# A change to a kernel

A Trainium2 kernel in raw Bass. Each change is traced through the code before it is run; then its result is given, and at the end why.

## The inputs

From the reference program:

~~~python
D_MODEL = 1024
BATCH = 1
SEQ = 512
DEPTH = 2
CHUNK = 64
N_MIXERS = 2
N_A = (DEPTH + 1) // 2
N_B = DEPTH // 2
D_RNN = D_MODEL
RG_BLOCKS = 4
RG_BW = D_RNN // RG_BLOCKS
CONV_W = 4
RG_C = 8.0
SB_HEADS = 16
SB_HEAD_DIM = D_MODEL // SB_HEADS
Q_BLOCK = 128
D_FF = int(math.ceil(8 * D_MODEL / 3 / 256) * 256)
RMS_EPS = 1e-6
DEPTH_2 = 1
GRID_W = 64
HEAD_DIM = 64
NA_HEADS = 8
NA_KH_MAX = 8
NA_KW = 16
NA_QBLK = 16
NA_BAND = 2 * NA_KW
NA_W = NA_HEADS * HEAD_DIM
GQA_HEADS = 8
GQA_KV_HEADS = 2
GQA_QBLK = 128
ROPE_THETA = 10000.0
GQA_Q_W = GQA_HEADS * HEAD_DIM
GQA_KV_W = GQA_KV_HEADS * HEAD_DIM
MEM_TOKENS = 256
MEM_HEADS = 4
MEM_HEAD_DIM = 128
MEM_W = MEM_HEADS * MEM_HEAD_DIM
N_BRANCH = 3
BRANCH_WIDTH = 512
GATE_W = N_BRANCH * D_MODEL
IN_W = 3 * NA_W + GQA_Q_W + 2 * GQA_KV_W + MEM_W + GATE_W
N_EXPERTS = 16
EC_CAPACITY_FACTOR = 2
D_FF_EXPERT = 1024
LN_EPS = 1e-5
DN_ALPHA = (2 * DEPTH_2) ** 0.25
DN_BETA = (8 * DEPTH_2) ** -0.25
NEG_INF = -1e30
def setup_inputs(seed=0):
    out = dict(first_inputs(seed))
    for name, value in second_inputs(seed + 1).items():
        if name != "x":
            out[name + "_2"] = value
    return out
def setup_inputs(seed=0):
    import zlib
    import numpy as np
    out = dict(_drawn_inputs(seed))
    spreads = {}
    factors = {'norm_mix_g': 2.92,
     'a_b_r': 8.0,
     'a_b_i': 8.0,
     'b_gate_2': 8.0,
     'na_rpb_2': 29.273,
     'gqa_q_gain_2': 8.0,
     'gqa_k_gain_2': 8.0,
     'ln2_b_2': 2.75}
    for name, (base, spread) in spreads.items():
        noise = np.random.default_rng([zlib.crc32(name.encode()), seed]).standard_normal(out[name].shape)
        drawn = base * np.exp(spread * noise) if base else spread * noise
        out[name] = __import__('jax').numpy.asarray(drawn.astype(out[name].dtype))
    for name, factor in factors.items():
        out[name] = (out[name] * factor).astype(out[name].dtype)
    return out
~~~

## The kernel

This version passes the check below. Parts that the changes do not touch are left out, as marked.

~~~python
import math
from collections import namedtuple
from contextlib import ExitStack
import numpy as np
import concourse.bass as bass
from concourse import mybir
F = mybir.dt.float32
R = mybir.dt.float32r
B16 = mybir.dt.bfloat16
ALU = mybir.AluOpType
ACT = mybir.ActivationFunctionType
AX = mybir.AxisListType
T = 512
D = 1024
DC = 8
FF = 2816
FH = 11
ALPHA = 2.0 ** 0.25
RMS_EPS = 1e-6
LN_EPS = 1e-5
NRAW = 6
NLATE = 4
NSPL = 3
AHEAD = 2
NE = 16
CAP = 64
NEARLY = 10
NRING = 16
SPARE = ((4, 23), (0, 39), (1, 39))
NBACK = 4
NGATE = 5
NWARM = 21
VEC = {}
# ... lines 34 to 39 left out
NVEC = _at
CST = {}
# ... lines 42 to 46 left out
NCST = _at
NORMS = (("gmix", 0), ("gffn", 0), ("gmix", 8), ("gffn", 8), ("gfin", 0))
OFF = (0, 512, 1024, 896)
WID = (512, 384, 256, 128)
BAND = (0, 8, 24, 32)
class Signal:
    def __init__(self, sem, known, step=1):
        self.sem, self.known, self.step, self.n, self.at = sem, known, step, 0, {}
    def did(self, *event):
        self.n += self.step
        self.at[event] = self.n
        return self.sem, self.step
    def also(self, *event):
        self.at[event] = self.n
    def __call__(self, *event):
        return self.sem, self.known[event] if self.known is not None else 1
# ... lines 63 to 65 left out
    def __init__(self):
        self.steps, self.units, self.groups = [], [], {}
        self.bank, self.before = {}, {}
        self.free, self.freed = list(range(8)), {}
        self.rounded = set()
    def add(self, *step):
        self.steps.append(step)
    def claim(self, *key):
        b = self.free.pop(0)
        self.bank[key], self.before[key] = b, self.freed.get(b)
    def release(self, key, signal, *event):
        b = self.bank[key]
        assert b not in self.free
        self.freed[b] = (signal, event)
        self.free.append(b)
    def only(self, *which):
        self.free = list(which)
    def unit(self, name, idx, tiles):
        self.units.append((name, idx, tiles))
        return len(self.units) - 1
    def group(self, key, units, rhs, fresh=False, n=T, k0=0):
        parts = [u if isinstance(u, Part) else Part(self.unit(*u), 0, u[2], True) for u in units]
        self.groups[key] = Group(parts, sum(p.tiles for p in parts), n, rhs, fresh, k0)
        self.claim(*key)
    def tiles(self, key, k0, k1):
        g, k = self.groups[key], 0
        for p in g.units:
            a, b = max(k, k0), min(k + p.tiles, k1)
            if a < b:
                if a == k and p.first == 0:
                    self.add("split_low" if p.u + AHEAD in self.rounded else "split", p.u + AHEAD)
                self.add("mm", key, a, b)
            k += p.tiles
    def lin(self, key, units, rhs, fresh=False, n=T, k0=0):
        self.group(key, units, rhs, fresh, n, k0)
        self.tiles(key, 0, self.groups[key].total)
    def lin_steps(self, key, units, rhs, done, fresh=False, n=T, size=4):
        self.group(key, units, rhs, fresh, n)
        total = self.groups[key].total
        for k in range(0, total, size):
            self.tiles(key, k, min(k + size, total))
            if k + size >= total:
                done()
            yield
    def last(self, key):
        return "g", *key
def step(gen, n=1):
    for _ in range(n):
        if gen is not None:
            next(gen, None)
def finish(gen):
    for _ in gen:
        pass
def rglru_order(o):
    def x(c):
        o.lin(("x", c), [("win", (8 + c,), 8)], "h")
    def x_scaled(c):
        o.add("x_scaled", c)
        o.release(("x", c), "scaled", "x", c)
    def gates(n):
        u = len(o.units)
        o.units.append(("wri", (n,), 8))
        o.add("split", u + AHEAD)
        for p in range(2):
            for w in range(2):
                o.claim("ri", n, p, w)
        o.add("gates", n, u)
    def sigmoid(n, p, w):
        o.add("sigmoid", n, p, w)
        o.release(("ri", n, p, w), "gate", "ri", n, p, w)
    def sigmoids(n):
        for p in range(2):
            for w in range(2):
                sigmoid(n, p, w)
    def gt(c):
        o.lin(("gt", c), [("win", (c,), 8)], "h")
    def gelu_in(c):
        o.add("gelu_in", c // 2, c % 2)
        o.release(("gt", c), "scaled", "gt", c)
    def scan(n):
        o.add("gelu", n)
        o.add("scan", n)
    def out(c, last):
        key = ("out", 0, c, "last") if last else ("out", 0, c)
        add_x(o, key, c)
        if last or c > 3:
            o.add("high", 1, c)
            o.add("low", 1, c)
# ... lines 154 to 228 left out
    def out_part(c):
        o.lin(("out", 0, c), [("wout", (c, slice(None), slice(0, 6)), 6)], "y", fresh=c == 0)
# ... lines 231 to 261 left out
def rest(o, n):
    o.claim("rs", n)
    o.add("rest", n)
    o.release(("rs", n), "root", "rs", n)
def add_x(o, key, c, mul=1.0):
    o.add("add_x", key, c, mul)
    o.release(key, "xup", *key)
# ... lines 269 to 293 left out
                def done(c=c, i=i):
                    if c == 0 and i == 0:
                        o.bank[("rs", 2)], o.before[("rs", 2)] = 0, at[0]
                        o.add("rest", 2)
                        at[0] = ("root", ("rs", 2))
                    o.add("qkv", c, i)
                    o.release(("qkv", c, i), "scaled", "qkv", c, i)
# ... lines 301 to 307 left out
            def done(c=c):
                add_x(o, ("out", 1, c), c)
# ... lines 310 to 316 left out
    def natural(c):
        o.claim("vn", c)
        o.add("vn", c)
        o.release(("vn", c), "turned", "vn", c)
    def values(c):
        o.claim("val", c)
        o.add("values", c)
        o.add("heads", c)
        o.release(("val", c), "lo", "o", c)
# ... lines 326 to 350 left out
    def halves():
        while added:
            c = added.pop(0)
            o.add("high", 3, c)
            o.add("low", 3, c)
# ... lines 356 to 383 left out
    def claim_out(*key):
        b = 6 + oring[0] % 2
        oring[0] += 1
        o.bank[key], o.before[key] = b, obank[b]
    def release_out(key, signal, *event):
        obank[o.bank[key]] = (signal, event)
    def natural(key):
        o.claim(*key)
        o.add("natural", key)
        o.release(key, "turned", *key)
    def gate(g, d, size=4):
        def done():
            o.add("gate2", g, d)
            o.release(("gate", g, d), "scaled", "gate", g, d)
        gates.add((g, d))
        yield from o.lin_steps(("gate", g, d), [("w2", (22 + 8 * g + d,), 8)], "h", done, size=size)
    def branch(g, d, size=4):
        def done():
            o.add("branch", g, d)
            o.release(("br", g, d), "gated", "br", g, d)
        if (g, d) not in gates:
            yield from gate(g, d, size)
        yield from o.lin_steps(("br", g, d), [("wbr", (g, d), 4)], ("yp", g), done, fresh=d == 0, size=size)
    def branches(g, size=4):
        for d in range(DC):
            yield from branch(g, d, size)
    def mem_query(h):
        def done():
            if h == 0:
                rest(o, 4)
                o.claim("floor")
                o.add("floor")
                o.release(("floor",), "roped", "floor")
            started[0] = h
            o.add("qm", h)
            o.release(("qm", h), "scaled", "qm", h)
        yield from o.lin_steps(("qm", h), [("w2", (18 + h,), 8)], "h", done, fresh=h == 0)
# ... lines 421 to 444 left out
        def done():
            if name == "k":
                o.add("rope_a", name)
                o.release(("rope", name), "scaled", "rope", name)
            else:
                o.add("query", name)
                o.release(("rope", name), "sq", "rope", name)
                o.add("exchange", name)
# ... lines 453 to 492 left out
        def score(u, k):
            key = ("ms", h, u)
            o.claim(*key)
            o.add("mem_score", h, u, k)
            o.release(key, "prob", *key)
        def turn(u, k):
            key = ("mt", h, u)
            o.claim(*key)
            o.add("mem_turn", h, u, k)
            o.release(key, "turn", *key)
            def values():
                claim_out("mo", h)
                o.add("mem_values", h)
                release_out(("mo", h), "lo", "b", 8 + h)
            return values if u == 3 else None
        return {"n": 4, "there": lambda: started[0] >= h, "score": score, "turn": turn}
    def values_gq():
        def done():
            o.add("vg")
            o.release(("vg",), "scaled", "vg")
        yield from o.lin_steps(("vg",), [("w2", (17,), 8)], "h", done)
        natural(("vgn",))
# ... lines 515 to 534 left out
        def score(u, k):
            for y in range(2):
                o.claim("gs", c, u, y)
            o.add("gqa_score", c, u)
            for y in range(2):
                o.release(("gs", c, u, y), "prob", "gs", c, u, y)
# ... lines 541 to 546 left out
            def values():
                if u == 1:
                    claim_out("go", c)
                o.add("gqa_values", c, u)
                if u == 3:
                    release_out(("go", c), "lo", "b", 4 + c)
# ... lines 553 to 557 left out
                def done(name=name):
                    o.add(name, c)
                    o.release((name, c), "scaled", name, c)
# ... lines 561 to 570 left out
        def score(u, k):
            for y in range(2):
                o.claim("ns", c, u, y)
            o.add("na_score", c, u)
            for y in range(2):
                o.release(("ns", c, u, y), "masked", "ns", c, u, y)
# ... lines 577 to 584 left out
            def values():
                if u == 0:
                    claim_out("no", c)
                o.add("na_values", c, u)
                if u == 3:
                    release_out(("no", c), "lo", "b", c)
# ... lines 591 to 593 left out
    def gqa_work():
        br = branches(2, 2)
        for c in range(1, 4):
            q = rope(f"q{c}", 12 + c, 2)
            for w in "qqqqbbqbbqbb" if c == 1 else "qqqqbbqbbqbbbb":
                step(q if w == "q" else br)
                yield
        yield from br
        yield from na_pairs[0]["qkv"]()
    def na_work():
        br = branches(1, 2)
        for c in range(1, 4):
            q = na_pairs[c]["qkv"]()
            for w in "qqqqqqqqqqqqbbbbqqbbbbbbbb":
                step(q if w == "q" else br)
                yield
        yield from br
        for d in range(2):
            yield from gate(0, d, 2)
# ... lines 613 to 625 left out
    for tb in range(4):
# ... lines 627 to 636 left out
def experts_order(o, us):
# ... lines 638 to 652 left out
    def turned(tb):
        def run():
            for h in range(2):
                o.claim("xt", tb, h)
            o.add("x_turn", tb)
            o.release(("xt", tb, 0), "xnat", tb)
            o.release(("xt", tb, 1), "route", "xt", tb)
        return run
# ... lines 661 to 671 left out
    for tb in range(3):
# ... lines 673 to 706 left out
    def gather(q, d):
        o.claim("ga", q, d)
        o.add("gather", q, d)
        o.release(("ga", q, d), "xs", q, d)
    def scatter(i, *tbs):
        for tb in tbs:
            for h in range(2):
                o.claim("sc", i, tb, h)
                o.add("scatter", i, tb, h)
                o.release(("sc", i, tb, h), "xup", "sc", i, tb, h)
    def back(c):
        if c == 0:
            o.add("ident")
        if c:
            o.claim("xb", c - 1)
            o.add("back_turn", c - 1)
            o.release(("xb", c - 1), "xup", "back", c - 1)
        if c < DC:
            o.claim("xr", c)
            o.add("back", c)
            o.release(("xr", c), "back", c)
    def carry(tb, *halves):
        for h in halves:
            o.claim("fin", tb, h)
            o.add("carry", tb, h)
# ... lines 732 to 776 left out
        def y_out(n):
            o.add("y_out", i, n)
            o.release(("y", i, n), "lo", "y2", i, n)
# ... lines 780 to 792 left out
    def scattered(h, *tbs):
        for tb in tbs:
            o.add("scatter", 7, tb, h)
    o.add("down", 7, 0)
    carry(2, 1)
    o.add("down", 7, 1)
    o.add("down_half", 0, 0)
    o.add("down_half", 0, 1)
    y_out(0)
    o.add("down_half", 1, 0)
    scattered(0, 0, 1, 2)
    for tb in range(3):
        o.add("stat", 1, tb, 0)
    o.add("down_half", 1, 1)
    carry(3, 0)
    scattered(0, 3)
    y_out(1)
    o.add("stat", 1, 3, 0)
    scattered(1, 0, 1, 2)
    carry(3, 1)
    scattered(1, 3)
    def normed(tb):
        o.add("norm", 1, tb)
        o.release(("fin", tb, 0), "lnx", "x", 1, tb)
        if tb % 2 == 0:
            o.release(("fin", tb, 1), "lnx", "x", 1, tb, 1)
        for c in (0, 2):
            if tb % 2 == 0:
                o.claim("ot", tb // 2, c)
            o.add("out_turn", tb, c)
    def right(tb):
        o.add("norm_right", tb)
        o.release(("fin", tb, 1), "ln", "x", 1, tb)
        for c in (4, 6):
            o.claim("ot", tb // 2, c)
            o.add("out_turn", tb - 1, c)
            o.add("out_turn", tb, c)
    for tb in range(4):
        o.add("stat", 1, tb, 1)
        if tb:
            normed(tb - 1)
    right(1)
    normed(3)
    right(3)
    for half in range(2):
        for c in range(0, DC, 2):
            o.add("out", half, c)
def whole_order():
    o = Order()
    rglru_order(o)
    ffn_order(o, 0, 2)
    sb_order(o)
    ffn_order(o, 1, 4)
    us = mixer2_order(o)
    o.n_dense = len(o.units)
    experts_order(o, us)
    return o
def program(nc, I, OUT, plan, stop=None):
    o = whole_order()
    S = {}
    with ExitStack() as ctx:
        def sb(name, shape, dt=F, cx=None):
            return (cx or ctx).enter_context(nc.sbuf_tensor(name, shape, dt))
        def signal(name, step=1):
            S[name] = Signal(ctx.enter_context(nc.semaphore("s_" + name)), plan[name] if plan is not None else None, step)
            return S[name]
        PS = ctx.enter_context(nc.psum_tensor("PS", [128, 8, 512], F))
        X = sb("X", [128, DC, T])
        V = sb("V", [128, NVEC])
        C = sb("C", [128, NCST])
        LC = sb("LC", [128, 16])
        WRT = sb("WRT", [128, DC, NE])
        AF = sb("AF", [128, 4 * NE])
        PO = sb("PO", [128, 4 * NE])
        SM = sb("SM", [128, 16])
        PICK = sb("PICK", [128, 16])
        LV = sb("LV", [128, 1])
        dense = ExitStack()
        RS = sb("RS", [128, T], F, dense)
        ST = sb("ST", [128, T], F, dense)
        SQ = sb("SQ", [128, 2, T], F, dense)
        SA = sb("SA", [128, T], F, dense)
        HH = sb("HH", [128, DC, T], R, dense)
        HL = sb("HL", [128, DC, T], R, dense)
        RAW = [sb(f"RAW{i}", [128, 1024], F, dense) for i in range(NLATE)]
# ... lines 878 to 880 left out
        XT = sb("XT", [128, 2, 4, 256], F, dense)
        WH = [sb(f"WH{i}", [128, 1024], R, dense) for i in range(NSPL)]
        WL = [sb(f"WL{i}", [128, 1024], R, dense) for i in range(NSPL)]
        GX = sb("GX", [128, 2, T], F, dense)
# ... lines 885 to 888 left out
        YH = sb("YH", [128, DC, T], R, ph)
        YL = sb("YL", [128, DC, T], R, ph)
        XB = [sb(f"XB{i}", [128, T + 4], F, ph) for i in range(2)]
        XC = [sb(f"XC{i}", [128, T], F, ph) for i in range(4)]
        XCH = [sb(f"XCH{i}", [128, T], R, ph) for i in range(4)]
        XCL = [sb(f"XCL{i}", [128, T], R, ph) for i in range(4)]
        GG = [sb(f"GG{i}", [128, T], F, ph) for i in range(2)]
        RI = [sb(f"RI{i}", [128, 2, T], F, ph) for i in range(2)]
        pa = ExitStack()
        ON = sb("ON", [128, 128], F, pa)
        WM = sb("WM", [128, T], R, pa)
        pa.close()
        TA = [sb(f"TA{i}", [128, 3, T], F, ph) for i in range(2)]
# ... lines 902 to 912 left out
        OH = sb("OH", [128, DC, T], R, ph)
        OL = sb("OL", [128, DC, T], R, ph)
        QK = [sb(f"QK{i}", [128, 3, T], F, ph) for i in range(2)]
        VN = [sb(f"VN{i}", [128, T], F, ph) for i in range(2)]
        ZP = [sb(f"ZP{i}", [128, 1280], F, ph) for i in range(2)]
        WT = [sb(f"WT{i}", [128, 1280], F, ph) for i in range(2)]
        IB = sb("IB", [128, 256], B16, ph)
        ph.close()
        ph = ExitStack()
        YP = [sb(f"YP{i}", [128, 2, 4, T], R, ph) for i in range(2)]
        ACC = sb("ACC", [128, DC, T], F, ph)
        HB = sb("HB", [128, 24], F, ph)
        pa = ExitStack()
        pk = ExitStack()
        AT = sb("AT", [128, 4, T], F, pk)
        pk.close()
        VZ = sb("VZ", [128, 2, T], F, pa)
        KS = sb("KS", [128, 2, T], R, pa)
        pm = ExitStack()
        MKV = sb("MKV", [128, 4, 2, 256], F, pm)
        QM = sb("QM", [128, 2, T], F, pm)
        PM = [sb(f"PM{i}", [128, 256], F, pm) for i in range(3)]
        PT = [sb(f"PT{i}", [128, 2, T], F, pm) for i in range(2)]
# ... lines 936 to 938 left out
        PG = [sb(f"PG{i}", [128, T], F, pg) for i in range(4)]
        pg.close()
        pn = ExitStack()
        BM = [None] * 4
        NV, BI = [None] * 2, [None] * 2
# ... lines 944 to 948 left out
        NB = sb("NB", [128, 4, 256], F, pn)
# ... lines 950 to 954 left out
        GH = sb("GH", [128, DC, T], R, ph)
        GL = sb("GL", [128, DC, T], R, ph)
# ... lines 957 to 960 left out
        XF = sb("XF", [128, 4, D], F, pa)
        pa.close()
        XL = sb("XL", [128, 4, D], R, px)
        early = [sb(f"SL{i}", [128, 2048], F, px) for i in range(3)]
        XH = sb("XH", [128, 4, D], R, px)
        pa = ExitStack()
        WK = sb("WK", [64, 256], F, pa)
        UT = sb("UT", [128, 256], R, pa)
        CH = sb("CH", [128, 8 * NE], R, pa)
        PQ = sb("PQ", [128, 8 * NE], F, pa)
        LT = sb("LT", [128, T], F, pa)
        AP2 = sb("AP2", [128, 2, 2, 32], F, pa)
        T8 = sb("T8", [64, CAP + 1], F, pa)
        TB = sb("TB", [NE, CAP + 1], F, pa)
        TH = sb("TH", [NE, 1], F, pa)
        pa.close()
        XS = sb("XS", [128, DC, 256], F, px)
        PE = sb("PE", [128, 4, 256], R, px)
        HG = [sb("HG", [128, 512], F, px)[:, :], C[:, CST["ones"] + 2048:CST["ones"] + 2560]]
        HT = [t.rearrange("p (c n) -> p c n", n=128) for t in HG]
# ... lines 981 to 988 left out
        YOH = sb("YOH", [128, D], R, px)
        YOL = sb("YOL", [128, D], R, px)
        GT = [sb(f"GT{i}", [128, T], R, px) for i in range(2)]
        SL = early + late + once + x_slots
        assert CST["ones"] + 2560 == NCST and len(early) == NEARLY and len(SL) == NRING + len(SPARE)
        BN = sb("BN", [128, 4, 2, 6], F, px)
        MV = sb("MV", [128, 4, 2], F, px)
        SD = sb("SD", [128, 3, 4], F, px)
        GA = sb("GA", [128, 8], F, px)
        IR = sb("IR", [128, 128], R, px)
# ... lines 999 to 1006 left out
        lin, red, att, tr, ex = (signal(n) for n in ("lin", "red", "att", "tr", "ex"))
        whs, hi, sq, root, gate, soft, prob, turn, silu, yout, xnat, lnx = (signal(n) for n in (
            "whs", "hi", "sq", "root", "gate", "soft", "prob", "turn", "silu", "yout", "xnat", "lnx"))
        wlo, summed, lo, rsv, scaled, conv, xup, turned, stick, smax, masked, gated, roped, route, xs, mul, ln = (
            signal(n) for n in ("wlo", "summed", "lo", "rsv", "scaled", "conv", "xup", "turned", "stick", "smax",
                                "masked", "gated", "roped", "route", "xs", "mul", "ln"))
        sa, pool, acc, xnl, back = (signal(n) for n in ("sa", "pool", "acc", "xnl", "back"))
        def vec(n, i=0):
            return V[:, VEC[n] + i:VEC[n] + i + 1]
        def cst(n, a=0, w=128):
            return C[:, CST[n] + a:CST[n] + a + w]
        ident, ones, bones, anti = cst("ident"), cst("ones"), cst("bones"), cst("anti")
        MF = AT[:, :, :].rearrange("p a (b n) -> p (a b) n", n=256)
        MMH = YP[1][:, 0, :, :].rearrange("p a (b n) -> p (a b) n", n=256)
        MML = YP[1][:, 1, :, :].rearrange("p a (b n) -> p (a b) n", n=256)
        NQ = [AT[:, 2 - 2 * i:4 - 2 * i, :] for i in range(2)]
        VG, Z = VZ[:, 0, :], VZ[:, 1, :]
        VC = GX[:, 0, :]
        FLOOR = PO[:, 0:8]
        RQ = {f"q{c}": AF[:, 8 * (c % 2):8 * (c % 2) + 8] for c in range(4)}
        ROPE = {"k": (KS[:, 0, :], KS[:, 1, :])}
        for c in range(4):
            ROPE[f"q{c}"] = YP[1][:, 0, c, :], YP[1][:, 1, c, :]
        BEFORE = {"q0": "k", "q1": "q0", "q2": "q1", "q3": "q2"}
        NT = [t[:, :].rearrange("p (j n) -> p j n", n=128) for t in (ST, SA)]
# ... lines 1032 to 1034 left out
        def rows(tb, h):
            return X[:, 4 * h:4 * h + 4, 128 * tb:128 * tb + 128]
        def bank(*key):
            return PS[:, o.bank[key], :]
        def by_row(t):
            return t.rearrange("p (r c i) -> p r c i", r=8, c=4)
        def by_column(t):
            return t.rearrange("p (c n) -> p c n", c=4)[:, :, ::-1].rearrange("p c (r i) -> p r c i", i=16)
        def window(cb, t):
            return t.rearrange("p (r w) -> p r w", r=8)[:, :, BAND[cb]:BAND[cb] + 32]
        def heads_bank(h):
            return PS[:, 3 * h:3 * h + 3, :].rearrange("p a b -> p (a b)")
        def freed(*key):
            name, event = o.before[key]
            return S[name](*event)
# ... lines 1050 to 1073 left out
        def slot(i):
            return where[i]
        def sp_program(e):
# ... lines 1077 to 1092 left out
            for n, i in enumerate(issue):
# ... lines 1094 to 1102 left out
                elif i == SPARE[1][0]:
                    e.wait_ge(*ex("lg", 3))
                if j in last_in:
                    e.wait_ge(*ex("w", last_in[j] // 2))
# ... lines 1107 to 1113 left out
            for half, c in ((0, 2), (0, 0), (0, 6), (0, 4), (1, 2), (1, 6)):
                t = slice(256 * half, 256 * half + 256)
                e.wait_ge(*(lnx if c % 4 == 0 else ln)("out", half, c + 1))
                e.dma_start(OUT[c:c + 2, :, t].rearrange("c p n -> p c n"), X[:, c:c + 2, t]).then_inc(*d_out.did(half, c))
            e.wait_ge(*d_out(1, 6))
            e.wait_ge(*d_end(1, 4))
        def pool_program(e):
            e.memset(WM[:, :].bitcast(F), 1.0).then_inc(*pool.did("warm"))
            e.memset(ON[:, :], 1.0).then_inc(*pool.did("ones"))
            for i in range(2):
                e.memset(XB[i][:, 0:4], 0.0).then_inc(*pool.did("pad", i))
            for kind, *a in o.steps:
                if kind == "high" and a[0]:
# ... lines 1127 to 1132 left out
                elif kind == "decay_root":
                    n, = a
                    for p in range(2):
                        u = TA[p][:, 2, :]
                        e.wait_ge(*gate("mult", n, p))
                        e.wait_ge(*pool("ix", n, p))
                        e.tensor_tensor(u, u, RI[p][:, 1, :], ALU.mult).then_inc(*pool.did("u", n, p))
                elif kind == "m2_consts":
                    e.wait_ge(*xup("d", 1, 1, DC - 1))
                    e.dma_start(MF, I["mem"]).then_inc(*d_mem.did())
                elif kind == "na_bias":
# ... lines 1144 to 1148 left out
                    else:
                        e.wait_ge(*pool("bm", c - 2, 3))
                    for p in range(2):
                        for r in range(8):
# ... lines 1153 to 1155 left out
                elif kind == "na_mask":
                    c, cb = a
                    f = BAND[cb] - 16 * cb + 16
                    if c:
                        e.wait_ge(*tr("nt", c - 1, cb))
                    elif cb == 1:
                        e.wait_ge(*att("go", 3, 3))
                    if cb == 0:
                        e.wait_ge(*gated("mask", 1))
                        e.wait_ge(*d_bias[c % 2](c, 1, 7))
                    m = cst("mask", 256 * (0, 1, 1, 2)[cb], 256).rearrange("p (a w) -> p a w", a=8)
                    e.tensor_tensor(BM[cb][:, :, :].rearrange("p y (a w) -> p y a w", a=8),
                                    BI[c % 2][:, :, :].rearrange("p y (a w) -> p y a w", a=8)[:, :, :, f:f + 32],
                                    m.unsqueeze(1).to_broadcast([128, 2, 8, 32]), ALU.add).then_inc(
                        *pool.did("bm", c, cb))
                elif kind == "x_turn":
                    tb, = a
                    e.wait_ge(*tr("xt", tb, 1))
                    e.wait_ge(*hi("xh", tb))
                    e.tensor_tensor(XL[:, tb, :], XF[:, tb, :], XH[:, tb, :].bitcast(F), ALU.subtract).then_inc(
                        *xnl.did(tb))
                elif kind == "branch" and a[0] == 1:
                    _, d = a
                    e.wait_ge(*gated("br", 1, d))
                    e.tensor_tensor(ACC[:, d, :], ACC[:, d, :], GX[:, d % 2, :], ALU.add).then_inc(*acc.did(1, d))
        def pool_norm(e, n, c):
            e.wait_ge(*sq(n, c))
            if c == 0:
                e.tensor_copy(SA[:, :], SQ[:, 0, :]).then_inc(*sa.did(n, 0))
            else:
                e.wait_ge(*sa(n, c - 1))
                e.tensor_tensor(SA[:, :], SA[:, :], SQ[:, c % 2, :], ALU.add).then_inc(*sa.did(n, c))
        def x_ready(e, n, c):
            if n == 0:
                e.wait_ge(*d_x[c]())
            else:
                e.wait_ge(*xup(*((None, ("out", 0, c) if c > 3 else ("out", 0, c, "last"), ("d", 0, 1, c), ("out", 1, c) if c % 2 else ("out", 1, c, "last"),
                                  ("d", 1, 1, c))[n])))
        def act_split(e, u):
            n = units[u][2] * 128
            e.wait_ge(*d_raw[raw_of[u]](u))
            if u >= NSPL:
                e.wait_ge(*lin("u", u - NSPL))
            e.activation(WH[u % NSPL][:, 0:n], RAW[raw_of[u]][:, 0:n], ACT.Copy).then_inc(*whs.did("u", u))
        def act_softmax(e, key, P, Sc, k, scale, free):
            if free is not None:
                e.wait_ge(*free)
            e.wait_ge(*smax("m", *key))
            e.activation(P, Sc, ACT.Exp, bias=SM[:, 4 * k + 1:4 * k + 2], scale=scale,
                         accum_out=SM[:, 4 * k + 2:4 * k + 3]).then_inc(*prob.did(*key))
        def act_turn(e, key, dst, n):
            e.wait_ge(*tr(*key))
            e.activation(dst, bank(*key)[:, 0:128 * n].rearrange("p (j q) -> p j q", j=n), ACT.Copy).then_inc(
                *turn.did(*key))
        def act_program(e):
            for c in range(DC):
                e.dma_start(X[:, c, :], I["x"][:, c, :]).then_inc(*d_x[c].did())
            for kind, *a in o.steps:
# ... lines 1214 to 1228 left out
                elif kind == "squares":
                    e.dma_start(C[:, :], I["cst"]).then_inc(*d_cst.did("c"))
                    e.dma_start(WRT[:, :, :], I["wrt"]).then_inc(*d_cst.did())
                    for c in range(DC):
                        e.activation(S0[:, c, :], X[:, c, :], ACT.Square).then_inc(*sq.did(0, c))
# ... lines 1234 to 1239 left out
                elif kind == "taps":
# ... lines 1241 to 1243 left out
                    if c >= 4:
                        e.wait_ge(*pool("ix", c // 2 - 2, p))
                    e.activation(XC[s][:, :], XB[p][:, 4:T + 4], ACT.Identity, bias=vec("cb", c),
                                 scale=vec("cw", 24 + c)).then_inc(*gate.did("tap", c))
# ... lines 1248 to 1261 left out
                elif kind == "sigmoid":
                    n, p, w = a
                    e.wait_ge(*lin("ri", n, p, w))
                    if n:
                        e.wait_ge(*pool("u", n - 1, p))
                    e.activation(RI[p][:, w, :], bank("ri", n, p, w), ACT.Sigmoid,
                                 bias=vec(("br", "bi")[w], 2 * n + p)).then_inc(*gate.did("ri", n, p, w))
# ... lines 1269 to 1326 left out
                elif kind == "gate2":
                    g, d = a
                    G = ACC[:, d, :] if g == 2 else GX[:, d % 2, :]
# ... lines 1330 to 1410 left out
                    if u == 3:
                        e.wait_ge(*att("no", c, 3))
                        e.activation(by_row(YP[0][:, 0, c, :]), by_column(bank("no", c)), ACT.Copy).then_inc(*hi.did("b", c))
                elif kind == "merged":
                    d, = a
                    e.wait_ge(*gated("acc", d))
                    e.activation(GH[:, d, :], ACC[:, d, :], ACT.Copy, scale=0.5).then_inc(*hi.did("g", d))
                elif kind == "stat":
                    n, tb, h = a
                    if h == 0:
                        continue
                    e.wait_ge(*ln("var", n, tb))
                    e.activation(SD[:, 0, tb:tb + 1], MV[:, tb, 1:2], ACT.Sqrt, bias=vec("eps", 1)).then_inc(
                        *lnx.did("sd", n, tb))
                elif kind == "norm":
                    n, tb = a
                    e.wait_ge(*ln("shift", n, tb))
                    first = 256 if (n, tb) == (0, 3) else 0
                    if first:
                        e.activation(XF[:, tb, 0:first], bank("mix", tb, 0)[:, 0:first], ACT.Identity,
                                     bias=SD[:, 2, tb:tb + 1], scale=SD[:, 1, tb:tb + 1]).then_inc(*lnx.did("x", n, tb, "half"))
                    e.activation(XF[:, tb, first:512], bank(("mix", "fin")[n], tb, 0)[:, first:512], ACT.Identity,
                                 bias=SD[:, 2, tb:tb + 1], scale=SD[:, 1, tb:tb + 1]).then_inc(*lnx.did("x", n, tb))
                    if n and tb % 2 == 0:
                        e.activation(XF[:, tb, 512:1024], bank("fin", tb, 1), ACT.Identity, bias=SD[:, 2, tb:tb + 1],
                                     scale=SD[:, 1, tb:tb + 1]).then_inc(*lnx.did("x", 1, tb, 1))
                elif kind == "x_turn":
                    tb, = a
                    if tb == 3:
                        for part in range(2):
                            e.wait_ge(*tr("xt", 3, part))
                            e.activation(rows(3, 0)[:, 2 * part:2 * part + 2],
                                         bank("xt", 3, part)[:, 0:256].rearrange("p (c t) -> p c t", c=2),
                                         ACT.Copy).then_inc(*xnat.did("xt3", part))
                        continue
                    e.wait_ge(*tr("xt", tb, 0))
                    e.activation(rows(tb, 0), bank("xt", tb, 0).rearrange("p (c t) -> p c t", c=4), ACT.Copy).then_inc(
                        *xnat.did(tb))
                    e.wait_ge(*ln("x", 0, tb))
                    if tb == 0:
                        e.wait_ge(*wlo("u", nu - 1))
                    if tb < 2:
                        e.activation(XH[:, tb, :], XF[:, tb, :], ACT.Copy).then_inc(*hi.did("xh", tb))
                elif kind == "evict_lg" and a[0] == 0:
                    e.wait_ge(*ex("lg", 2))
                    e.activation(LT[:, 0:384], bank("lg", 0)[:, 0:384], ACT.Identity, bias=LV[:, :]).then_inc(*xnat.did("lt"))
                elif kind == "affinity":
                    e.wait_ge(*route("sub"))
                    e.activation(AF[:, :], AF[:, :], ACT.Exp).then_inc(*prob.did("route"))
                elif kind == "xh_late":
                    tb, = a
                    e.wait_ge(*ln("x", 0, tb))
                    e.activation(XH[:, tb, :], XF[:, tb, :], ACT.Copy).then_inc(*hi.did("xh", tb))
                elif kind == "silu":
# ... lines 1465 to 1490 left out
                elif kind == "back":
# ... lines 1492 to 1494 left out
                    if c == 0:
                        e.wait_ge(*xs("alpha"))
                    e.activation(HG[c % 2], bank("xr", c), ACT.Identity,
                                 bias=LC[:, 8 + c:9 + c], scale=LC[:, c:c + 1]).then_inc(*back.did(c))
# ... lines 1499 to 1516 left out
        def dve_split(e, u):
            n = units[u][2] * 128
            wh, wl, raw = WH[u % NSPL][:, 0:n], WL[u % NSPL][:, 0:n], RAW[raw_of[u]][:, 0:n]
            e.wait_ge(*whs("u", u))
            e.tensor_tensor(wl, raw, wh.bitcast(F), ALU.subtract).then_inc(*wlo.did("u", u))
        def dve_low(e, dst, src, high, *event):
            e.wait_ge(*hi(*event))
            e.tensor_tensor(dst, src, high.bitcast(F), ALU.subtract).then_inc(*lo.did(*event))
        def dve_scaled(e, dst, src, done, event, m=1.0, r=None):
            r = RS[:, 0:T] if r is None else r
            e.wait_ge(*lin(*done))
            if m == 1.0:
                e.tensor_tensor(dst, src, r, ALU.mult).then_inc(*scaled.did(*event))
            else:
                e.scalar_tensor_tensor(out=dst, in0=src, scalar=m, in1=r, op0=ALU.mult, op1=ALU.mult).then_inc(
                    *scaled.did(*event))
        def dve_softmax_max(e, key, Sc, k, scale):
            m, nm = SM[:, 4 * k:4 * k + 1], SM[:, 4 * k + 1:4 * k + 2]
            if Sc is not None:
                e.wait_ge(*att(*key))
                e.tensor_reduce(m, Sc, AX.X, ALU.max).then_inc(*masked.did(*key))
            e.wait_ge(*masked(*key))
            e.tensor_scalar(nm, m, -scale, None, ALU.mult).then_inc(*smax.did("m", *key))
        def dve_softmax_div(e, key, P, k):
            su, ri = SM[:, 4 * k + 2:4 * k + 3], SM[:, 4 * k + 3:4 * k + 4]
            e.wait_ge(*prob(*key))
            e.reciprocal(ri, su).then_inc(*smax.did("r", *key))
            e.wait_ge(*smax("r", *key))
            e.tensor_scalar(P, P, ri, None, ALU.mult).then_inc(*smax.did("p", *key))
        def dve_program(e):
            for kind, *a in o.steps:
# ... lines 1548 to 1570 left out
                elif kind == "x_scaled":
                    c, = a
                    if c < 2:
                        e.wait_ge(*pool("pad", c))
                    dve_scaled(e, XB[c % 2][:, 4:T + 4], bank("x", c), o.last(("x", c)), ("x", c))
                elif kind == "taps":
# ... lines 1577 to 1608 left out
                elif kind == "scan":
                    n, = a
                    for p in range(2):
                        e.wait_ge(*pool("u", n, p))
                        e.tensor_tensor_scan(TA[p][:, 1, :], TA[p][:, 0, :], TA[p][:, 2, :], 0.0, ALU.mult,
                                             ALU.add).then_inc(*conv.did("h", n, p))
# ... lines 1615 to 1640 left out
                elif kind == "sb_consts":
                    e.tensor_copy(IB[:, 0:128], ident).then_inc(*stick.did("ident"))
                    e.tensor_copy(IB[:, 128:256], cst("nmask")).then_inc(*stick.did("consts"))
                elif kind == "qkv":
                    c, i = a
# ... lines 1646 to 1666 left out
                elif kind == "m2_consts":
                    for n, (a0, w) in enumerate(((0, 512), (512, 256))):
                        e.wait_ge(*red("mask", n))
                        e.tensor_copy(cst("mask", a0, w), bank(("mask", "mask2")[n])[:, 0:w]).then_inc(
                            *gated.did("mask", n, "copy"))
                        if n == 1:
                            e.memset(LV[:, :], 0.0).then_inc(*gated.did("lv"))
                            e.wait_ge(*gated("lv"))
                            e.tensor_copy(LV[0:NE, :], bank("mask2")[0:NE, 256:257]).then_inc(*gated.did("lb"))
                            for g in range(1, 4):
                                if g > 1:
                                    e.wait_ge(*gated("pick", g - 1))
                                b = 32 * g + 16 * (g % 2)
                                e.tensor_tensor(PICK[:, :], PICK[:, :] if g > 1 else cst("ident", 0, 16),
                                                cst("ident", b, 16), ALU.add).then_inc(*gated.did("pick", g))
                            e.tensor_tensor(WRT[:, :, :], WRT[:, :, :],
                                            V[:, VEC["l1g"]:VEC["l1g"] + DC].unsqueeze(2).to_broadcast([128, DC, NE]),
                                            ALU.mult).then_inc(*scaled.did("router"))
                        gated.also("mask", n)
                    e.tensor_reduce(SM[:, 0:1], cst("swap"), AX.X, ALU.add).then_inc(*roped.did("sign"))
                    e.wait_ge(*roped("sign"))
                    e.tensor_scalar(cst("sin", 0, 512), cst("sin", 0, 512), SM[:, 0:1], -1.0, ALU.mult, ALU.mult).then_inc(
                        *roped.did("signed"))
                    e.tensor_scalar(HB[:, :], V[:, VEC["bg"]:VEC["bg"] + 24], 0.5, None, ALU.mult).then_inc(*gated.did("hb"))
# ... lines 1691 to 1723 left out
                elif kind == "gate2":
                    g, d = a
                    G = ACC[:, d, :] if g == 2 else GX[:, d % 2, :]
# ... lines 1727 to 1731 left out
                elif kind == "branch":
                    g, d = a
                    G = ACC[:, d, :] if g == 2 else GX[:, d % 2, :]
# ... lines 1735 to 1780 left out
                elif kind == "rope_c":
                    name, = a
                    e.wait_ge(*d_pair(name))
                    e.tensor_tensor(SQ[:, 1, :], SQ[:, 1, :], cst("sin", 0, 512), ALU.mult).then_inc(*roped.did("sin", name))
                    e.tensor_tensor(Z, Z, cst("cos", 0, 512), ALU.mult).then_inc(*roped.did("cos", name))
                    e.wait_ge(*roped("sin", name))
                    e.wait_ge(*roped("cos", name))
# ... lines 1788 to 1791 left out
                elif kind == "gqa_score":
# ... lines 1793 to 1808 left out
                    for y in range(2):
                        P = PG[2 * (u % 2) + y][:, :]
# ... lines 1811 to 1833 left out
                elif kind == "na_score":
                    c, u = a
                    k = 8 * (u % 2)
                    e.wait_ge(*att("ns", c, u))
                    e.wait_ge(*pool("bm", c, u))
                    for y in range(2):
                        S2 = BM[u][:, y, :]
# ... lines 1841 to 1855 left out
                elif kind == "stat":
                    n, tb, h = a
                    e.wait_ge(*(ex("sc", 7, tb, h) if n else lin("mix", tb, h)))
                    e.bn_stats(BN[:, tb, h, :], bank(("mix", "fin")[n], tb, h)).then_inc(*ln.did("stat", n, tb, h))
                    if h == 0:
                        continue
                    e.wait_ge(*ln("stat", n, tb, 1))
                    e.bn_aggr(MV[:, tb, :], BN[:, tb, :, :]).then_inc(*ln.did("var", n, tb))
                elif kind == "norm":
                    n, tb = a
                    r = SD[:, 1, tb:tb + 1]
                    e.wait_ge(*lnx("sd", n, tb))
                    e.reciprocal(r, SD[:, 0, tb:tb + 1]).then_inc(*ln.did("rs", n, tb))
                    e.wait_ge(*ln("rs", n, tb))
                    e.tensor_scalar(SD[:, 2, tb:tb + 1], MV[:, tb, 0:1], r, -1.0, ALU.mult, ALU.mult).then_inc(
                        *ln.did("shift", n, tb))
                    if n == 0:
                        e.wait_ge(*ln("shift", 0, tb))
                        first = 256 if tb == 3 else 0
                        if first:
                            e.tensor_scalar(XF[:, tb, 512:512 + first], bank("mix", tb, 1)[:, 0:first], r, SD[:, 2, tb:tb + 1],
                                            ALU.mult, ALU.add).then_inc(*ln.did("x", 0, tb, "half"))
                        e.tensor_scalar(XF[:, tb, 512 + first:1024], bank("mix", tb, 1)[:, first:512], r, SD[:, 2, tb:tb + 1],
                                        ALU.mult, ALU.add).then_inc(*ln.did("x", 0, tb))
                elif kind == "norm_right":
                    tb, = a
                    e.wait_ge(*ln("shift", 1, tb))
                    e.tensor_scalar(XF[:, tb, 512:1024], bank("fin", tb, 1), SD[:, 1, tb:tb + 1], SD[:, 2, tb:tb + 1],
                                    ALU.mult, ALU.add).then_inc(*ln.did("x", 1, tb))
                elif kind == "x_turn":
                    tb, = a
                    if tb == 3:
                        for part in range(2):
                            e.wait_ge(*tr("xt", 3, 2 + part))
                            e.tensor_copy(rows(3, 1)[:, 2 * part:2 * part + 2],
                                          bank("xt", 3, 2 + part)[:, 0:256].rearrange("p (c t) -> p c t", c=2)).then_inc(
                                *route.did("xt3", 2 + part))
                        e.memset(AP2[:, :, :, :], 0.0).then_inc(*route.did("pad"))
                        e.memset(T8[:, 0:1], 4.0).then_inc(*route.did("top"))
                        continue
# ... lines 1896 to 1900 left out
                    e.tensor_scalar(LT[:, 384:512], bank("lg", 3)[:, 384:512], LV[:, :], None, ALU.add).then_inc(
                        *route.did("lt"))
# ... lines 1903 to 2073 left out
        def pe_turn(e, key, parts):
            for j, src in enumerate(parts):
                m = e.transpose(bank(*key)[:, 128 * j:128 * j + 128], src, ident)
                if j == len(parts) - 1:
                    m.then_inc(*tr.did(*key))
        def pe_program(e):
            for kind, *a in o.steps:
                if kind == "mm":
                    pe_tiles(e, *a)
                elif kind == "warm0":
                    e.wait_ge(*pool("warm"))
                    for i in range(NWARM):
                        m = e.matmul(bank("warm0"), WM[:, 0:128], WM[:, :], start=True, stop=True)
                    m.then_inc(*red.did("warm0"))
                elif kind == "rest":
                    n, = a
                    if n == 0:
                        e.wait_ge(*pool("ones"))
                    elif n == 1:
                        e.wait_ge(*d_cst())
# ... lines 2094 to 2328 left out
                elif kind == "x_turn":
                    tb, = a
                    if tb == 3:
                        for r in range(2):
                            for h in range(2):
                                part = 2 * h + r
                                e.wait_ge(*freed("xt", 3, part))
                                done = (0, 3) if r else (0, 3, "half")
                                e.wait_ge(*(ln if h else lnx)("x", *done))
                                for c in range(2):
                                    x0 = 256 * part + 128 * c
# ... lines 2340 to 2342 left out
                    for h in range(2):
                        e.wait_ge(*freed("xt", tb, h))
                        e.wait_ge(*(ln if h else lnx)("x", 0, tb))
                        pe_turn(e, ("xt", tb, h), [XF[:, tb, 512 * h + 128 * c:512 * h + 128 * c + 128] for c in range(4)])
                elif kind == "logits":
                    tb, = a
                    if tb % 3 == 0:
                        e.wait_ge(*freed("lg", tb))
                    if tb == 0:
                        e.wait_ge(*scaled("router"))
                    for r in range(2):
# ... lines 2354 to 2359 left out
                        for c in (2 * r, 2 * r + 1, 2 * r + 4, 2 * r + 5):
                            g = 2 * (c // 4) + c % 2
                            m = e.matmul(bank("lg", tb // 3 * 3)[32 * g:32 * g + 32, 128 * tb:128 * tb + 128],
                                         WRT[:, c - c % 2:c - c % 2 + 2, :].rearrange("p c n -> p (c n)"),
                                         X[:, c, 128 * tb:128 * tb + 128], start=r == 0, stop=r == 1, skip_group_check=True)
                    m.then_inc(*ex.did("lg", tb))
                elif kind == "warm":
                    w, n = a
# ... lines 2368 to 2391 left out
                elif kind == "least":
                    e.wait_ge(*freed("least"))
                    e.wait_ge(*route("least"))
                    e.transpose(bank("least")[:, 0:NE], TH[:, :].to_broadcast([NE, 128]), ident[0:NE, 0:NE]).then_inc(
                        *tr.did("least"))
                elif kind == "places":
# ... lines 2398 to 2496 left out
                elif kind == "scatter":
# ... lines 2498 to 2507 left out
                    e.matmul(out, hot, YOH[:, cols], start=i < 7, stop=False, skip_group_check=True)
                    e.matmul(out, hot, YOL[:, cols], start=False, stop=True, skip_group_check=True).then_inc(
                        *ex.did("sc", i, tb, h))
                elif kind == "back":
# ... lines 2512 to 2514 left out
                        e.wait_ge(*hi("ident"))
                    for tb in range(4):
                        out, cols = bank("xr", c)[:, 128 * tb:128 * tb + 128], slice(128 * c, 128 * c + 128)
                        e.matmul(out, XH[:, tb, cols], IR[:, :], start=True, stop=False, skip_group_check=True)
                        m = e.matmul(out, XL[:, tb, cols], IR[:, :], start=False, stop=True, skip_group_check=True)
                    m.then_inc(*ex.did("xr", c))
                elif kind == "back_turn":
                    c, = a
                    e.wait_ge(*freed("xb", c))
                    e.wait_ge(*back(c))
                    pe_turn(e, ("xb", c), [HG[c % 2][:, 128 * tb:128 * tb + 128] for tb in range(4)])
                elif kind == "carry":
                    tb, h = a
                    out, cols = bank("fin", tb, h), slice(512 * h, 512 * h + 512)
                    e.wait_ge(*freed("fin", tb, h))
                    e.wait_ge(*lo("sum", tb, h))
                    e.matmul(out, IR[:, :], XH[:, tb, cols], start=True, stop=False, skip_group_check=True)
                    e.matmul(out, IR[:, :], XL[:, tb, cols], start=False, stop=False, skip_group_check=True)
                elif kind == "out_turn":
                    tb, c = a
                    e.wait_ge(*(lnx("x", 1, tb) if c < 4 else ln("x", 1, tb) if tb % 2 else lnx("x", 1, tb, 1)))
                    if tb % 2 == 0:
                        e.wait_ge(*freed("ot", tb // 2, c))
                    for y in range(2):
                        f = 256 * y + 128 * (tb % 2)
                        m = e.transpose(bank("ot", tb // 2, c)[:, f:f + 128],
                                        XF[:, tb, 128 * (c + y):128 * (c + y) + 128], ident)
                    if tb % 2:
                        m.then_inc(*tr.did("ot", tb // 2, c))
        with nc.Block() as block:
            block.sync(sp_program)
            block.gpsimd(pool_program)
            block.scalar(act_program)
            block.vector(dve_program)
            block.tensor(pe_program)
    return {name: s.at for name, s in S.items()}
def _consts():
    c = np.zeros((128, NCST), np.float32)
    i = np.arange(128)
    def put(n, a):
        c[:, CST[n]:CST[n] + a.shape[1]] = a
# ... lines 2556 to 2579 left out
    put("iota", np.tile(np.arange(1, 65, dtype=np.float32), (128, 1)))
    return c
def _tiles(w):
    k, n = w.shape
    return np.ascontiguousarray(w.reshape(k // 128, 128, n // 128, 128).transpose(2, 1, 0, 3))
# ... lines 2585 to 2588 left out
    def put(n, v):
        vec[:, VEC[n]:VEC[n] + v.shape[1]] = v
# ... lines 2591 to 2642 left out
def _build(nc, arrays, plan, stop=None):
    aps = {n: nc.dram_tensor(f"in_{n}_dram", a.shape, mybir.dt.from_np(a.dtype), kind="ExternalInput").ap()
           for n, a in arrays.items()}
    out = nc.dram_tensor("out_dram", (DC, 128, T), F, kind="ExternalOutput").ap()
    return program(nc, aps, out, plan, stop)
def kernel(**inputs):
    import concourse.bacc as _bacc
    from concourse.bass_utils import run_bass_kernel_spmd as _run
    arrays = _layout(inputs)
    plan = _build(_bacc.Bacc("TRN2", target_bir_lowering=False, num_devices=1), arrays, None)
    nc = _bacc.Bacc("TRN2", target_bir_lowering=False, num_devices=1)
    _build(nc, arrays, plan)
    r = _run(nc, [{f"in_{n}_dram": a for n, a in arrays.items()}], core_ids=[0])
    got = r.results[0]["out_dram"]
    return np.ascontiguousarray(got.reshape(D, T).T)[None]
~~~

## The check

Each version is built for the chip and then run in the instruction-level simulator with its race detector on. The run must end, and the outputs must be finite and agree with the reference within bounds. A version can fail by a data race, a semaphore race, a deadlock, NaN or inf, wrong values, a read of memory that it has not written, or a refusal by the build. The simulator fills memory that was never written with NaN and refuses most reads of bytes that still belong to an earlier tile.

## Change 1, to the kernel above

~~~diff
--- before.py
+++ after.py
@@ -811,6 +811,7 @@
     scattered(1, 0, 1, 2)
     carry(3, 1)
     scattered(1, 3)
+    o.add("keep", 2)
     def normed(tb):
         o.add("norm", 1, tb)
         o.release(("fin", tb, 0), "lnx", "x", 1, tb)
@@ -1426,6 +1427,8 @@
                     n, tb = a
                     e.wait_ge(*ln("shift", n, tb))
                     first = 256 if (n, tb) == (0, 3) else 0
+                    if (n, tb) == (1, 3):
+                        e.wait_ge(*ex("keep"))
                     if first:
                         e.activation(XF[:, tb, 0:first], bank("mix", tb, 0)[:, 0:first], ACT.Identity,
                                      bias=SD[:, 2, tb:tb + 1], scale=SD[:, 1, tb:tb + 1]).then_inc(*lnx.did("x", n, tb, "half"))
@@ -2530,6 +2533,14 @@
                     e.wait_ge(*lo("sum", tb, h))
                     e.matmul(out, IR[:, :], XH[:, tb, cols], start=True, stop=False, skip_group_check=True)
                     e.matmul(out, IR[:, :], XL[:, tb, cols], start=False, stop=False, skip_group_check=True)
+                elif kind == "keep":
+                    n, = a
+                    zero = AP2[:, 0, 0, NE:NE + 1].to_broadcast([128, 128])
+                    e.wait_ge(*ln("stat", 1, 3, 0))
+                    for x in range(n):
+                        m = e.matmul(bank("fin", 3, 0), zero, C[:, 0:512], start=False, stop=x == n - 1,
+                                     skip_group_check=True)
+                    m.then_inc(*ex.did("keep"))
                 elif kind == "out_turn":
                     tb, c = a
                     e.wait_ge(*(lnx("x", 1, tb) if c < 4 else ln("x", 1, tb) if tb % 2 else lnx("x", 1, tb, 1)))
~~~

### Trace

1. The diff by hunk.
 - `experts_order`: one step `("keep", 2)` after `scattered(1, 3)`, before the final norms.
 - ACT `norm`: for (1, 3), a new `e.wait_ge(*ex("keep"))`.
 - PE: a `keep` branch. It waits for `ln("stat", 1, 3, 0)`, then issues two matmuls into `bank("fin", 3, 0)`. Stationary is `AP2[:, 0, 0, NE:NE+1]` broadcast to [128, 128], moving is `C[:, 0:512]`, `start=False`. The second increments `ex`.

2. Does the new wait deadlock? The DVE order is `stat` (1,0,0), (1,1,0), (1,2,0), then (1,3,0). The last waits for `ex("sc", 7, 3, 0)`, which PE issues in `scattered(0, 3)`, before `keep`. PE then meets `ln("stat", 1, 3, 0)`, which needs nothing later on PE. ACT reaches `norm` (1,3) after `normed(2)` and `right(1)`. PE passes `keep` before any `out_turn`, so `keep` needs no final ACT output. No cycle appears.

3. Is the semaphore value exact? `m.then_inc(*ex.did("keep"))` adds one step at its place in PE order. Both planning and real builds walk the same `o.steps`, so `known[("keep",)]` exists. All printed `ex.did` calls are on PE. The increment is on the second matmul, and MATMULs complete in program order.

4. Can `keep` collide in PSUM with a reader of bank `fin` 3,0? DVE reads it in `bn_stats`, whose completion is awaited. ACT reads it in `norm` (1,3), which now waits for `keep`. Its release is placed in `normed(3)`, so the bank's later claimant comes after the ACT read. `norm_right` reads `("fin", 3, 1)`, another key. The accesses are ordered.

5. Are shape and accumulation legal? Stationary is [128,128] fp32, moving is [128,512] fp32, output is 512 fp32, one 2 KiB bank. `carry(3, 0)` used `start=True` over that bank and the scatter matmuls wrote its columns, so the bits are set. `start=False` therefore adds to the stored sum, as the Trainium skill's PSUM page states. The change is harmless only if the product is exactly zero.

6. Who writes the stationary bytes? `e.memset(AP2[:, :, :, :], 0.0)` runs in DVE `x_turn` for tb 3. Column `NE` = 16 is plausibly left as padding while columns 0:16 are filled; the routing lines are left out. The name was initialised once, but is it still live at the end of the expert phase?

7. Allocation by bytes per partition, from the start of `pa`: WK 256*4 = 1024, UT 1024, CH 128*4 = 512, PQ 512, LT 2048. AP2 starts at 1024+1024+512+512+2048 = 5120 and occupies 2*2*32*4 = 512 bytes. Next T8, TB and TH are allocated, then `pa.close()`. The next allocation is `XS = sb("XS", [128, DC, 256], F, px)`, 8*256*4 = 8192 bytes. With the freed space reused from the same point, as this scoped layout is built to do, XS covers 0 to 8191 and therefore all of AP2. The chosen column is at 5120 + 16*4 = 5184. That is XS element 1296, namely c = 1296 // 256 = 5, n = 1296 - 1280 = 16: `XS[:, 5, 16]`.

8. Is XS written before `keep`? `gather(q, d)` fills it, with a release on `"xs"`, for the expert inputs. The expert products, `down` 7 and its scatters precede `keep` in PE order, so the gathers must have occurred. The column holds gathered activations, one generally nonzero value per partition. No printed step zeroes AP2 again.

9. Could this be an unwritten read or a race instead? Those bytes have been written, by the later buffer, and hold finite floats. PE must have waited for them to compute the expert inputs; that operand code is left out. The access names a closed allocation, but its physical bytes are initialised. Nothing printed shows a build rule against using the old handle.

10. What does the arithmetic do? Each output row gains `sum_p XS[p,5,16] * C[p,n]`, twice. `C[:, 0:512]` is the start of the constants; its order is left out, but an all-zero 512 columns would not hold tables such as identity or ones. The gain is finite and nonzero. `bn_stats` has already read the bank, so mean and variance exclude it. ACT `norm` (1,3) then scales the altered bank into `XF[:, 3, 0:512]`, and `out_turn` sends it to output.

11. Forecast: ordering, semaphores and shapes hold. The decisive fault is the supposed zero operand, whose storage XS has reused. It is met on every schedule and corrupts tokens 384 to 511, channels 0 to 511. A refusal of the stale handle is a lesser possibility; wrong finite values are the expected first failure.

Verdict before the run: it gives wrong values (chance of passing: 6 in 100).

### Result

The version read memory that it had not written, or went out of bounds.

~~~text
RuntimeError: Attempt to read data for sbuf tensor AP2 (id: 124) accessed memory that's potentially conflicting with
  - XS (line 856, 
~~~

## Trying a fix

Step 7 found it: `keep` reads `AP2` (id 124, its own number) after `XS` took its bytes; line 856 belongs to `XS`, where the message is cut. The repair needs a live zero column: `WRT`, allocated outside every closed scope and likely idle after the logits.

~~~diff
--- before.py
+++ after.py
@@ -1860,4 +1860,6 @@
                     n, tb, h = a
                     e.wait_ge(*(ex("sc", 7, tb, h) if n else lin("mix", tb, h)))
+                    if (n, tb, h) == (1, 3, 0):
+                        e.memset(WRT[:, 0, 0:1], 0.0).then_inc(*ln.did("zero"))
                     e.bn_stats(BN[:, tb, h, :], bank(("mix", "fin")[n], tb, h)).then_inc(*ln.did("stat", n, tb, h))
                     if h == 0:
@@ -2536,5 +2538,5 @@
                 elif kind == "keep":
                     n, = a
-                    zero = AP2[:, 0, 0, NE:NE + 1].to_broadcast([128, 128])
+                    zero = WRT[:, 0, 0:1].to_broadcast([128, 128])
                     e.wait_ge(*ln("stat", 1, 3, 0))
                     for x in range(n):
~~~

The memset follows DVE's wait for `ex("sc", 7, 3, 0)`, which comes after the logits on PE. The existing wait for `ln("stat", 1, 3, 0)` counts the memset's increment too. No space is added, and every `ln` count is planned anew. The remaining risks are a left-out late use of `WRT` and the live state of `C[:, 0:512]`, whose constants should be finite. Both look small, so a pass is likely. Chance of passing: 87 in 100.

The patched version passed the check.

The run confirms that a zero column in `WRT`, still allocated at `keep`, cures the fault; the patched version was not run on a chip. Both matmuls, their place and ACT's wait stay, so no part of the change is given up. That `WRT` is idle after the logits and that `C[:, 0:512]` is finite were guesses at left-out lines; the run met nothing against either. The memset adds one DVE instruction before the last `bn_stats` of a left half.

## Why change 1 failed

The rule that decides the case is the check's own: the simulator tracks which tensor bytes belong to. The check's text speaks of bytes that still belong to an earlier tile; the run shows that a read through the earlier tensor is refused too, once a later one has taken its bytes. A closed scope alone is no fault: all of these scopes close before the engine programs are built, and `warm0` reads `WM` after its `pa.close()` in the version that passes. What differs in `keep` is that it runs after the gathers have filled `XS`.

A chip checks no ownership. By the code's layout and the Trainium skill's PSUM page, the matmuls would add products of gathered activations and whatever `C[:, 0:512]` then holds where the written bits are set, after the statistics and before ACT's read. Wrong output is therefore expected there; not run.

The trace in hindsight. Steps 7 and 8 found the overlap, and the arithmetic recounts correctly. Step 9 stopped short at "Nothing printed shows a build rule against using the old handle." It asked whether the bytes were initialised, whether PE had waited for them and whether the build would object, while the stated check also looks, in the simulator, at which tensor the bytes belong to. That stops the run at the read, before any output is compared, so step 11 ranked a later consequence first. It did name the stale handle, but as a lesser possibility. Step 10 remains a fair account of the arithmetic on a chip, not run. The order and semaphore steps (2 to 4) hold: the patched version keeps that order and passed.

To carry over. When a late instruction reuses an old buffer as a constant, check which later tensor was given the same bytes and whether it has been written by then; a closed scope makes such reuse possible but is not itself the fault. Under this check most reads of bytes so taken over fail at the access itself, before wrong values can be compared.
